# A change to a kernel

A Trainium2 kernel in Tile. Each change is traced through the code before it is run; then its result is given, and at the end why.

## The inputs

From the reference program:

~~~python
D_MODEL = 2048
BATCH = 1
SEQ = 256
DEPTH = 1
SSM_EXPAND = 2
D_INNER = SSM_EXPAND * D_MODEL
SSM_HEAD_DIM = 64
SSM_HEADS = D_INNER // SSM_HEAD_DIM
SSM_GROUPS = 8
SSM_HEADS_PER_GROUP = SSM_HEADS // SSM_GROUPS
SSM_STATE = 128
SSM_CONV = 4
SSM_CHUNK = 256
D_XBC = D_INNER + 2 * SSM_GROUPS * SSM_STATE
ATTN_HEAD_DIM = 128
ATTN_HEADS = D_MODEL // ATTN_HEAD_DIM
D_ATTN = ATTN_HEADS * ATTN_HEAD_DIM
MOBA_BLOCK = 256
MOBA_TOPK = 3
MOBA_QCHUNK = 32
REL_BUCKETS = 32
REL_MAX_DIST = 128
D_FF = 5632
FFN_CONV = 3
EPS = 1e-6
IN_SPLITS = (D_INNER, D_XBC, SSM_HEADS, D_ATTN, D_ATTN, D_ATTN, 2 * D_MODEL)
D_IN_PROJ = sum(IN_SPLITS)
kernel_name = "hybrid_ssd_moba_convffn"
_drawn_inputs = setup_inputs
def setup_inputs(seed: int = 0) -> dict:
    key = jax.random.key(seed)
    ks = jax.random.split(key, 24)
    f32 = jnp.float32
    def nrm(k, shape, scale):
        return jax.random.normal(k, shape, f32) * scale
    dt0 = jnp.exp(jax.random.uniform(ks[5], (DEPTH, SSM_HEADS), f32, math.log(1e-3), math.log(1e-1)))
    return {
        "x": nrm(ks[0], (BATCH, SEQ, D_MODEL), 1.0),
        "attn_norm_w": 1.0 + nrm(ks[1], (DEPTH, D_MODEL), 0.02),
        "w_in": nrm(ks[2], (DEPTH, D_MODEL, D_IN_PROJ), D_MODEL ** -0.5),
        "b_gate": nrm(ks[3], (DEPTH, 2 * D_MODEL), 0.02),
        "ssm_conv_w": nrm(ks[4], (DEPTH, SSM_CONV, D_XBC), SSM_CONV ** -0.5),
        "ssm_conv_b": nrm(ks[6], (DEPTH, D_XBC), 0.02),
        "ssm_dt_bias": dt0 + jnp.log(-jnp.expm1(-dt0)),
        "ssm_a_log": jnp.log(jax.random.uniform(ks[7], (DEPTH, SSM_HEADS), f32, 1.0, 16.0)),
        "ssm_d": 1.0 + nrm(ks[8], (DEPTH, SSM_HEADS), 0.1),
        "ssm_norm_w": 1.0 + nrm(ks[9], (DEPTH, D_INNER), 0.02),
        "q_norm_w": 1.0 + nrm(ks[10], (DEPTH, ATTN_HEAD_DIM), 0.02),
        "k_norm_w": 1.0 + nrm(ks[11], (DEPTH, ATTN_HEAD_DIM), 0.02),
        "rel_bias": nrm(ks[12], (REL_BUCKETS, ATTN_HEADS), 0.5),
        "w_ssm_out": nrm(ks[13], (DEPTH, D_INNER, D_MODEL), D_INNER ** -0.5),
        "w_attn_out": nrm(ks[14], (DEPTH, D_ATTN, D_MODEL), D_ATTN ** -0.5),
        "w_out": nrm(ks[15], (DEPTH, D_MODEL, D_MODEL), D_MODEL ** -0.5),
        "ffn_norm_w": 1.0 + nrm(ks[16], (DEPTH, D_MODEL), 0.02),
        "w_up": nrm(ks[17], (DEPTH, D_MODEL, 2 * D_FF), D_MODEL ** -0.5),
        "ffn_conv_w": nrm(ks[18], (DEPTH, FFN_CONV, 2 * D_FF), FFN_CONV ** -0.5),
        "ffn_conv_b": nrm(ks[19], (DEPTH, 2 * D_FF), 0.02),
        "w_down": nrm(ks[20], (DEPTH, D_FF, D_MODEL), D_FF ** -0.5),
    }
def setup_inputs(seed=0):
    import zlib
    import numpy as np
    out = dict(_drawn_inputs(seed))
    spreads = {}
    factors = {'attn_norm_w': 3.18,
     'b_gate': 8.0,
     'ssm_conv_b': 3.889,
     'ssm_norm_w': 5.463,
     'q_norm_w': 8.0,
     'k_norm_w': 8.0,
     'ffn_norm_w': 4.356,
     'ffn_conv_b': 4.303,
     'ssm_d': 42.442}
    for name, (base, spread) in spreads.items():
        noise = np.random.default_rng([zlib.crc32(name.encode()), seed]).standard_normal(out[name].shape)
        drawn = base * np.exp(spread * noise) if base else spread * noise
        out[name] = __import__('jax').numpy.asarray(drawn.astype(out[name].dtype))
    for name, factor in factors.items():
        out[name] = (out[name] * factor).astype(out[name].dtype)
    return out
~~~

## The kernel

This version passes the check below.

~~~python
import math
import numpy as np
import concourse.bass as bass
import concourse.tile as tile
from concourse import mybir
F32 = mybir.dt.float32
F32R = mybir.dt.float32r
AF = mybir.ActivationFunctionType
ALU = mybir.AluOpType
MUL, ADD, SUB, MAX, MIN = ALU.mult, ALU.add, ALU.subtract, ALU.max, ALU.min
DM, T, DI, G, NS, H, HD, DFF = 2048, 256, 4096, 8, 128, 16, 128, 5632
KT = DM // 128
DXBC = DI + 2 * G * NS
NFF = DFF // 128
EPS = 1e-6
LN_EXP = "natural_log_exp_and_others"
NEG = -1.0e30
REL_BUCKETS, REL_MAX_DIST = 32, 128
_SMALL = {}
def _small_layout():
    off = 0
    for name, n in (("attn_w", 16), ("ffn_w", 16), ("b_gate", 32), ("conv_w", 192), ("conv_b", 48),
                    ("ssm_norm", 32), ("ssm_d", 32), ("qn", 1), ("kn", 1), ("dt_bias", 1), ("a_log", 1),
                    ("fconv_w", 264), ("fconv_b", 88), ("ident", 128), ("tri", 128)):
        _SMALL[name] = (off, n)
        off += n
    return off
NSMALL = _small_layout()
def _onehot():
    u = np.arange(384)
    dist = 255 - u
    n = np.maximum(dist, 0)
    max_exact = REL_BUCKETS // 2
    nf = np.maximum(n, 1).astype(np.float32)
    large = max_exact + (np.log(nf / np.float32(max_exact)) / np.float32(math.log(REL_MAX_DIST / max_exact))
                         * np.float32(REL_BUCKETS - max_exact)).astype(np.int32)
    large = np.minimum(large, REL_BUCKETS - 1)
    b = np.where(n < max_exact, n, large)
    oh = np.zeros((REL_BUCKETS + 1, 384), np.float32)
    oh[b[:256], u[:256]] = 1.0
    oh[REL_BUCKETS, 256:] = 1.0
    return oh
def _cm(w, c0, n):
    k = w.shape[0] // 128
    v = w[:, c0:c0 + n * 128].reshape(k, 128, n, 128).transpose(2, 1, 0, 3)
    return np.ascontiguousarray(v).reshape(n, 128, k * 128)
def _tm(w, c0, n):
    v = w[:, c0:c0 + n * 256].reshape(2, 8, 128, n, 256).transpose(3, 0, 2, 1, 4)
    return np.ascontiguousarray(v).reshape(n * 2, 128, 2048)
def _col(v):
    return v.reshape(-1, 128).T
def host_layout(a):
    x = np.asarray(a["x"])[0]
    w_in = np.asarray(a["w_in"])[0]
    zo, xo = 0, DI
    dto = DI + DXBC
    qo = dto + 64
    ko, vo, go = qo + DM, qo + 2 * DM, qo + 3 * DM
    z, xs = _cm(w_in, zo, 32), _cm(w_in, xo, 32)
    bm, cm = _cm(w_in, xo + DI, 8), _cm(w_in, xo + DI + G * NS, 8)
    wssd = np.stack([np.concatenate([z[4 * g:4 * g + 4], xs[4 * g:4 * g + 4], bm[g:g + 1], cm[g:g + 1]])
                     for g in range(G)])
    wq, wk = _tm(w_in, qo, 8), _tm(w_in, ko, 8)
    wdt = np.ascontiguousarray(w_in[:, dto:dto + 64].reshape(16, 128, 64).transpose(1, 0, 2)).reshape(128, 1024)
    wso = np.asarray(a["w_ssm_out"])[0].reshape(4, 8, 128, 8, 2, 128).transpose(0, 3, 2, 4, 1, 5)
    wd = np.asarray(a["w_down"])[0]
    cw = np.asarray(a["ssm_conv_w"])[0].reshape(4, 48, 128).transpose(2, 1, 0).reshape(128, 192)
    fw = np.asarray(a["ffn_conv_w"])[0].reshape(3, 88, 128).transpose(2, 1, 0).reshape(128, 264)
    parts = {
        "attn_w": _col(np.asarray(a["attn_norm_w"])[0]), "ffn_w": _col(np.asarray(a["ffn_norm_w"])[0]),
        "b_gate": _col(np.asarray(a["b_gate"])[0]), "conv_w": cw, "conv_b": _col(np.asarray(a["ssm_conv_b"])[0]),
        "ssm_norm": _col(np.asarray(a["ssm_norm_w"])[0]),
        "ssm_d": _col(np.repeat(np.asarray(a["ssm_d"])[0], 64)),
        "qn": np.asarray(a["q_norm_w"])[0][:, None], "kn": np.asarray(a["k_norm_w"])[0][:, None],
        "dt_bias": np.tile(np.asarray(a["ssm_dt_bias"])[0], 2)[:, None],
        "a_log": np.tile(np.asarray(a["ssm_a_log"])[0], 2)[:, None],
        "fconv_w": fw, "fconv_b": _col(np.asarray(a["ffn_conv_b"])[0]),
        "ident": np.eye(128, dtype=np.float32), "tri": np.triu(np.ones((128, 128), np.float32)),
    }
    small = np.concatenate([parts[n] for n in _SMALL], axis=1)
    assert small.shape == (128, NSMALL)
    rel = np.concatenate([np.asarray(a["rel_bias"]), np.full((1, H), NEG, np.float32)], axis=0)
    return {
        "xT": np.ascontiguousarray(x.T.reshape(16, 128, T).transpose(1, 0, 2)),
        "small": np.ascontiguousarray(small),
        "rel": np.ascontiguousarray(rel), "onehot": _onehot(),
        "wv": _tm(w_in, vo, 8),
        "wqk": np.ascontiguousarray(np.stack([wq.reshape(8, 2, 128, 2048), wk.reshape(8, 2, 128, 2048)], axis=1)),
        "wga": _cm(w_in, go + DM, 16), "wgs": _cm(w_in, go, 16),
        "wao": _cm(np.asarray(a["w_attn_out"])[0], 0, 16),
        "wdt": wdt, "wssd": wssd,
        "wso": np.ascontiguousarray(wso).reshape(4, 8, 128, 2048),
        "wout": _cm(np.asarray(a["w_out"])[0], 0, 16),
        "wup": _cm(np.asarray(a["w_up"])[0], 0, 88),
        "wd0": _cm(wd[:2048], 0, 16), "wd1": _cm(wd[2048:4096], 0, 16), "wd2": _cm(wd[4096:], 0, 16),
    }
class Spread:
    def __init__(self):
        self.work = []
    def add(self, gen, units):
        self.work.append([list_steps(gen), units])
    def tick(self):
        for w in self.work:
            n = -(-len(w[0]) // max(w[1], 1))
            for f in w[0][:n]:
                for g in (f if isinstance(f, list) else [f]):
                    g()
            w[0] = w[0][n:]
            w[1] -= 1
        self.work = [w for w in self.work if w[0]]
    def flush(self):
        while self.work:
            for w in self.work:
                w[1] = 1
            self.tick()
def list_steps(steps):
    return list(steps)
def build(nc, d, out):
    with tile.TileContext(nc) as tc:
        _body(tc, nc, d, out)
def _body(tc, nc, d, out):
    V, S, PE = nc.vector, nc.scalar, nc.tensor
    import contextlib
    ctx = contextlib.ExitStack()
    base = ctx.enter_context(tc.tile_pool(name="base", bufs=1))
    dram = ctx.enter_context(tc.tile_pool(name="dram", bufs=1, space=bass.MemoryType.DRAM))
    psum = ctx.enter_context(tc.tile_pool(name="psum", bufs=4, space=bass.MemoryType.PSUM))
    def unit(src, n=2048, before=None):
        raw = base.tile([128, 2048], F32, name="wraw", bufs=3)
        if before is None:
            nc.sync.dma_start(raw[:, :n], src)
        parts = []
        for c in range(2):
            hi = base.tile([128, 1024], F32R, name="whi", bufs=3)
            lo = base.tile([128, 1024], F32R, name="wlo", bufs=3)
            m = n // 2 if before is None else n // 4
            for i in range(0, n // 2, m):
                s = slice(c * n // 2 + i, c * n // 2 + i + m)
                if before is not None:
                    nc.sync.dma_start(raw[:, s], src[:, s])
                    before(2 * c + i // m)
                S.activation(hi[:, i:i + m], raw[:, s], AF.Copy)
                V.tensor_tensor(lo[:, i:i + m], raw[:, s], hi[:, i:i + m].bitcast(F32), op=SUB)
            parts.append((hi, lo))
        return parts
    def mm_tile():
        return psum.tile([128, 512], F32, name="mm", bufs=4)
    def c_tile():
        return psum.tile([128, 512], F32, name="cc", bufs=4)
    def cm_chunk(ps, part, xh, xl, k0, nk, first, last):
        hi, lo = part
        for k in range(nk):
            w = hi[:, k * 128:(k + 1) * 128]
            PE.matmul(ps, w, xh[:, k0 + k], start=first and k == 0, stop=False)
            PE.matmul(ps, w, xl[:, k0 + k], start=False, stop=False)
        for k in range(nk):
            PE.matmul(ps, lo[:, k * 128:(k + 1) * 128], xh[:, k0 + k], start=False, stop=last and k == nk - 1)
    def cm_unit(src, xh, xl, nk=16):
        parts = unit(src, nk * 128)
        ps = mm_tile()[:, :T]
        for c in range(2):
            cm_chunk(ps, parts[c], xh, xl, c * nk // 2, nk // 2, c == 0, c == 1)
        return ps
    def mm3(ps, ah, al, bh, bl, first=True, last=True):
        PE.matmul(ps, ah, bh, start=first, stop=False)
        PE.matmul(ps, ah, bl, start=False, stop=False)
        PE.matmul(ps, al, bh, start=False, stop=last)
    small = base.tile([128, NSMALL], F32, name="small")
    aw = base.tile([128, KT], F32, name="aw")
    rx = base.tile([128, 2], F32, name="rx")
    rx2 = base.tile([128, 2, 2], F32, name="rx2")
    base.tile([128, 232], F32, name="pad0")
    nc.sync.dma_start(aw, d["small"][:, _SMALL["attn_w"][0]:_SMALL["attn_w"][0] + KT])
    xs_slot = lambda name: base.tile([128, 8192], F32, name=name, tag="s32", bufs=3)
    def r32(name):
        t = base.tile([128, 2, 16, T], F32R, name=name, tag="s32", bufs=3)
        return t, t[:, 0], t[:, 1]
    _, hph, hpl = r32("hp")
    xt_full = xs_slot("xt")
    xt = xt_full[:, :16 * T].rearrange("p (k t) -> p k t", t=T)
    sq = xt_full[:, 16 * T:].rearrange("p (k t) -> p k t", t=T)
    S.preload_act_table_set(LN_EXP)
    nc.sync.dma_start(xt[:, 0:2], d["xT"][:, 0:2])
    def sm(name, i=0, n=1, rows=slice(0, 128)):
        o, _ = _SMALL[name]
        return small[rows, o + i:o + i + n]
    ident = sm("ident", 0, 128)
    ones = base.tile([128, 128], F32, name="ones")
    nc.gpsimd.memset(ones, 1.0)
    onesr = base.tile([128, 128], F32R, name="onesr")
    nc.gpsimd.memset(onesr.bitcast(F32), 1.0)
    def all_sum(pool, v, out, name, **kw):
        t = pool.tile([128, 2, T], F32R, name=name, **kw)
        S.activation(t[:, 0], v, AF.Copy)
        V.tensor_tensor(t[:, 1], v, t[:, 0].bitcast(F32), op=SUB)
        ps = c_tile()
        PE.matmul(ps.rearrange("p (a t) -> p a t", t=T), onesr, t, start=True, stop=True)
        S.activation(out, ps[:, T:], AF.Copy)
        V.tensor_tensor(out, ps[:, :T], out, op=ADD)
    def hp_split(k):
        S.activation(hph[:, k], xt[:, k], AF.Copy, scale=aw[:, k:k + 1])
        V.scalar_tensor_tensor(hpl[:, k], xt[:, k], aw[:, k:k + 1], hph[:, k].bitcast(F32), op0=MUL, op1=SUB)
    def rsq(pool, v, shape, name, bufs=1):
        return rsq_in(v, pool.tile(shape, F32, name=name + "_l", bufs=bufs),
                      pool.tile(shape, F32, name=name + "_r", bufs=bufs))
    def rsq_in(v, l, r):
        S.activation(l, v, AF.Ln)
        S.activation(r, l, AF.Exp, scale=-0.5)
        V.tensor_tensor(l, r, r, op=MUL)
        V.scalar_tensor_tensor(l, l, -0.5, v, op0=MUL, op1=MUL)
        V.scalar_tensor_tensor(r, l, 1.5, r, op0=ADD, op1=MUL)
        return r
    rb = base.tile([128, T], F32, name="rb")
    base.tile([128, 16], F32, name="pad1")
    def x_squares():
        for c in range(4):
            S.activation(sq[:, 4 * c:4 * c + 4], xt[:, 4 * c:4 * c + 4], AF.Square)
        for c in range(1, 4):
            V.tensor_tensor(sq[:, 0:4], sq[:, 0:4], sq[:, 4 * c:4 * c + 4], op=ADD)
        V.tensor_tensor(sq[:, 0:2], sq[:, 0:2], sq[:, 2:4], op=ADD)
        V.tensor_tensor(sq[:, 0], sq[:, 0], sq[:, 1], op=ADD)
    def x_stats(pool):
        pc = c_tile()
        for tt in range(2):
            PE.matmul(pc[:, tt:tt + 1], sq[:, 0, tt * 128:(tt + 1) * 128], ones[:, 0:1], start=True, stop=True)
        vb = pool.tile([128, T], F32, name="xvb")
        all_sum(pool, sq[:, 0], vb, "xsp")
        v = pool.tile([128, 2], F32, name="xv")
        V.tensor_scalar(v, pc[:, 0:2], 1.0 / DM, EPS, op0=MUL, op1=ADD)
        V.tensor_copy(rx, rsq(pool, v, [128, 2], "xc"))
        V.tensor_tensor(v, rx, rx, op=MUL)
        for h in range(2):
            V.tensor_scalar(rx2[:, :, h], v, 1.0 / HD, None, op0=MUL)
        V.tensor_scalar(vb, vb, 1.0 / DM, EPS, op0=MUL, op1=ADD)
        V.tensor_copy(rb, rsq(pool, vb, [128, T], "xb"))
    attn = contextlib.ExitStack()
    ap = attn.enter_context(tc.tile_pool(name="attn", bufs=1))
    qscale = ap.tile([128, 1], F32, name="qscale")
    brow = dram.tile([H, 384], F32, name="brow")
    brep = dram.tile([H, 128, 384], F32, name="brep")
    def bias_rows():
        rel = ap.tile([REL_BUCKETS + 1, H], F32, name="rel")
        oh = ap.tile([REL_BUCKETS + 1, 384], F32, name="oh")
        nc.gpsimd.dma_start(rel, d["rel"])
        nc.gpsimd.dma_start(oh, d["onehot"])
        pb = c_tile()
        PE.matmul(pb[:H, :384], rel, oh, start=True, stop=True)
        rows = ap.tile([H, 384], F32, name="brows")
        V.tensor_copy(rows, pb[:H, :384])
        nc.gpsimd.dma_start(brow, rows)
        nc.gpsimd.dma_start(brep, bass.AP(tensor=brow.tensor, offset=brow.offset, ap=[[384, H], [0, 128], [1, 384]]))
        V.tensor_scalar(qscale, sm("qn"), HD ** -0.5, None, op0=MUL)
    vt, vh, vl = None, None, None
    def tm_chunk(pst, part, k0, first, last):
        hi, lo = part
        for k in range(4):
            wh = hi[:, k * 256:(k + 1) * 256]
            for tt in range(2):
                ts = slice(tt * 128, (tt + 1) * 128)
                PE.matmul(pst[tt], hph[:, k0 + k, ts], wh, start=first and k == 0, stop=False)
                PE.matmul(pst[tt], hpl[:, k0 + k, ts], wh, start=False, stop=False)
        for k in range(4):
            wl = lo[:, k * 256:(k + 1) * 256]
            for tt in range(2):
                ts = slice(tt * 128, (tt + 1) * 128)
                PE.matmul(pst[tt], hph[:, k0 + k, ts], wl, start=False, stop=last and k == 3)
    def tm_units(srcs, after_unit, before=None, mid=None):
        pst = None
        for u in range(2):
            parts = unit(srcs[u], before=before and (lambda c, u=u: before(u, c)))
            if pst is None:
                pst = [mm_tile()[:, :256] for _ in range(2)]
            for c in range(2):
                tm_chunk(pst, parts[c], u * 8 + c * 4, u == 0 and c == 0, u == 1 and c == 1)
                if mid and u == 1 and c == 0:
                    mid()
            after_unit(u)
        return pst
    vt = base.tile([128, 2, 2, DM], F32R, name="vt", tag="s32", bufs=3)
    vh, vl = vt[:, 0], vt[:, 1]
    def evac(cb, pst):
        cs = slice(cb * 256, (cb + 1) * 256)
        for tt in range(2):
            S.activation(vh[:, tt, cs], pst[tt], AF.Copy, scale=rx[:, tt:tt + 1])
            V.scalar_tensor_tensor(vl[:, tt, cs], pst[tt], rx[:, tt:tt + 1], vh[:, tt, cs].bitcast(F32),
                                   op0=MUL, op1=SUB)
    for cb in range(8):
        def before(u, c):
            k = 8 * u + 2 * c
            if k < 14:
                nc.sync.dma_start(xt[:, k + 2:k + 4], d["xT"][:, k + 2:k + 4])
            hp_split(k)
            hp_split(k + 1)
        def after(u, cb=cb):
            if cb == 1 and u == 0:
                x_squares()
            if cb == 2 and u == 0:
                nc.sync.dma_start(small, d["small"])
            if cb == 4 and u == 0:
                bias_rows()
        pst = tm_units([d["wv"][2 * cb], d["wv"][2 * cb + 1]], after, before if cb == 0 else None,
                       (lambda: x_stats(ap)) if cb == 1 else None)
        if cb == 0:
            evac0 = pst
            continue
        if cb == 1:
            evac(0, evac0)
        evac(cb, pst)
    _, oh_, ol_ = r32("ot")
    pts = []
    for i in range(2):
        pth = ap.tile([128, 512], F32R, name=f"pth{i}")
        ptl = ap.tile([128, 512], F32R, name=f"ptl{i}")
        nc.gpsimd.memset(pth[:, 0:128].bitcast(F32), 0.0)
        nc.gpsimd.memset(ptl[:, 0:128].bitcast(F32), 0.0)
        pts.append((pth, ptl))
    def qk_post(pst, name):
        ss = ap.tile([128, 2, 2], F32, name=name + "ss", bufs=2)
        junk = ap.tile([128, 128], F32, name="junk", bufs=1)
        for tt in range(2):
            for h in range(2):
                S.activation(junk, pst[tt][:, h * 128:(h + 1) * 128], AF.Square, accum_out=ss[:, tt, h:h + 1])
        V.tensor_tensor(ss, ss, rx2, op=MUL)
        V.tensor_scalar(ss, ss, EPS, None, op0=ADD)
        r = rsq(ap, ss, [128, 2, 2], name + "r", bufs=2)
        raw = ap.tile([128, 2, 2, 128], F32, name=name + "n", bufs=1)
        for tt in range(2):
            V.tensor_scalar(r[:, tt], r[:, tt], rx[:, tt:tt + 1], None, op0=MUL)
            for h in range(2):
                V.tensor_scalar(raw[:, tt, h], pst[tt][:, h * 128:(h + 1) * 128], r[:, tt, h:h + 1], None, op0=MUL)
        return raw
    def attn_steps(j, qn, kn):
        st = {}
        steps = []
        def load_bias():
            st["b"] = ap.tile([128, 2, 256], F32, name="bias", bufs=1)
            src = bass.AP(tensor=brep.tensor, offset=brep.offset + 2 * j * 128 * 384 + 127,
                          ap=[[383, 128], [128 * 384, 2], [1, 256]])
            nc.gpsimd.dma_start(st["b"], src)
        def tr(key, n, w):
            def f():
                ps = c_tile()
                for h in range(2):
                    for tt in range(2):
                        PE.transpose(ps[:, h * 256 + tt * 128:h * 256 + (tt + 1) * 128], n[:, tt, h], ident)
                hi = ap.tile([128, 512], F32R, name=key + "h", bufs=1)
                lo = ap.tile([128, 512], F32R, name=key + "l", bufs=1)
                S.activation(hi, ps, AF.Copy, scale=w)
                V.scalar_tensor_tensor(lo, ps, w, hi.bitcast(F32), op0=MUL, op1=SUB)
                st[key] = (hi, lo)
            return f
        def scores(h):
            def f():
                qh, ql = st["q"]
                kh, kl = st["k"]
                ps = c_tile()
                ks = slice(h * 256, (h + 1) * 256)
                for tt in range(2):
                    qs = slice(h * 256 + tt * 128, h * 256 + (tt + 1) * 128)
                    mm3(ps[:, tt * 256:(tt + 1) * 256], qh[:, qs], ql[:, qs], kh[:, ks], kl[:, ks])
                p = ap.tile([128, 384], F32, name="p", bufs=2)
                mx = ap.tile([128, 2], F32, name="mx", bufs=2)
                V.tensor_tensor_reduce(p[:, 0:128], ps[:, 0:128], st["b"][:, h, 128:256], 1.0, -3.0e38, ADD, MAX,
                                       mx[:, 0:1])
                V.tensor_tensor_reduce(p[:, 128:384], ps[:, 256:512], st["b"][:, h], 1.0, -3.0e38, ADD, MAX,
                                       mx[:, 1:2])
                V.tensor_scalar(mx, mx, -1.0, None, op0=MUL)
                st["p", h], st["mx", h] = p, mx
            return f
        def soft(h):
            def f():
                p, mx = st["p", h], st["mx", h]
                sums = ap.tile([128, 2], F32, name="sums", bufs=2)
                S.activation(p[:, 0:128], p[:, 0:128], AF.Exp, bias=mx[:, 0:1], accum_out=sums[:, 0:1])
                S.activation(p[:, 128:384], p[:, 128:384], AF.Exp, bias=mx[:, 1:2], accum_out=sums[:, 1:2])
                V.reciprocal(sums, sums)
                V.tensor_scalar(p[:, 0:128], p[:, 0:128], sums[:, 0:1], None, op0=MUL)
                V.tensor_scalar(p[:, 128:384], p[:, 128:384], sums[:, 1:2], None, op0=MUL)
            return f
        def ptr(h):
            def f():
                p = st["p", h]
                ps = c_tile()
                PE.transpose(ps[:, 128:256], p[:, 256:384], ident)
                PE.transpose(ps[:, 256:384], p[:, 0:128], ident)
                PE.transpose(ps[:, 384:512], p[:, 128:256], ident)
                pth, ptl = pts[h]
                S.activation(pth[:, 128:512], ps[:, 128:512], AF.Copy)
                V.tensor_tensor(ptl[:, 128:512], ps[:, 128:512], pth[:, 128:512].bitcast(F32), op=SUB)
            return f
        def pv(h):
            def f():
                if h == 0:
                    st["o"] = c_tile()
                pth, ptl = pts[h]
                hc = slice((2 * j + h) * 128, (2 * j + h + 1) * 128)
                po = st["o"][:, h * 256:(h + 1) * 256]
                for kt in range(2):
                    ps_ = slice(256, 512) if kt == 0 else slice(0, 256)
                    mm3(po, vh[:, kt, hc], vl[:, kt, hc], pth[:, ps_], ptl[:, ps_], kt == 0, kt == 1)
                if h == 1:
                    o = st["o"].rearrange("p (h t) -> p h t", t=T)
                    S.activation(oh_[:, 2 * j:2 * j + 2], o, AF.Copy)
                    V.tensor_tensor(ol_[:, 2 * j:2 * j + 2], o, oh_[:, 2 * j:2 * j + 2].bitcast(F32), op=SUB)
            return f
        return [[load_bias, tr("q", qn, qscale), tr("k", kn, sm("kn"))], [scores(0), scores(1), soft(0), soft(1)],
                [ptr(0), ptr(1)], [pv(0), pv(1)]]
    sp = Spread()
    for j in range(8):
        qp = tm_units([d["wqk"][j, 0, 0], d["wqk"][j, 0, 1]], lambda u: sp.tick())
        qn = qk_post(qp, "q")
        kp = tm_units([d["wqk"][j, 1, 0], d["wqk"][j, 1, 1]], lambda u: sp.tick())
        kn = qk_post(kp, "k")
        sp.flush()
        sp.add(attn_steps(j, qn, kn), 4)
    ma = [dram.tile([128, T], F32, name=f"ma{i}") for i in range(KT)]
    gs = [dram.tile([128, T], F32, name=f"gs{i}") for i in range(KT)]
    mid = contextlib.ExitStack()
    gpsA = []
    def gate_attn(o):
        pg = cm_unit(d["wga"][o], hph, hpl)
        g = gate_pool.tile([128, T], F32, name="g", bufs=5)
        V.tensor_tensor(g, pg, rb, op=MUL)
        S.activation(g, g, AF.Sigmoid, bias=sm("b_gate", 16 + o))
        return g
    gate_pool = base
    gl = {}
    for o in range(4):
        gl[o] = gate_attn(o)
        sp.tick()
    sp.flush()
    attn.close()
    hnt, hnh, hnl = r32("hn")
    xb = mid.enter_context(tc.tile_pool(name="xb", bufs=1))
    def hn_steps():
        steps = []
        for c in range(4):
            def f(c=c):
                xr = xb.tile([128, 4, T], F32, name="xr", bufs=2)
                S.dma_start(xr, d["xT"][:, 4 * c:4 * c + 4])
                for k in range(4):
                    V.scalar_tensor_tensor(xr[:, k], xr[:, k], sm("attn_w", 4 * c + k), rb, op0=MUL, op1=MUL)
                ks = slice(4 * c, 4 * c + 4)
                S.activation(hnh[:, ks], xr, AF.Copy)
                V.tensor_tensor(hnl[:, ks], xr, hnh[:, ks].bitcast(F32), op=SUB)
            steps.append(f)
        return steps
    sp.add(hn_steps(), 8)
    for o in range(KT):
        if o >= 4:
            gl[o] = gate_attn(o)
            sp.tick()
        po = cm_unit(d["wao"][o], oh_, ol_)
        g = gl.pop(o)
        V.tensor_tensor(g, g, po, op=MUL)
        nc.gpsimd.dma_start(ma[o], g)
        sp.tick()
    sp.flush()
    mid.close()
    ssd = contextlib.ExitStack()
    sd = ssd.enter_context(tc.tile_pool(name="ssd", bufs=1))
    slotA = xs_slot("slotA")
    yacc = slotA[:, :KT * T].rearrange("p (k t) -> p k t", t=T)
    pre = [slotA[:, KT * T:KT * T + 10 * T].rearrange("p (k t) -> p k t", t=T),
           sd.tile([128, 10, T], F32, name="pre1")]
    yt = base.tile([128, 2, 2, 8, T], F32R, name="yt", tag="s32", bufs=3)
    o = (KT + 10) * T
    comb = slotA[:, o:o + T]
    acol = slotA[:, o + T:o + 2 * T].rearrange("p (a b) -> p a b", b=128)
    yz = slotA[:, o + 2 * T:o + 6 * T].rearrange("p (k t) -> p k t", t=T)
    acs = dram.tile([64, T], F32, name="acs")
    na = sd.tile([128, 1], F32, name="na")
    def dt_unit():
        raw = base.tile([128, 2048], F32, name="wraw", bufs=3)
        nc.sync.dma_start(raw[:, :1024], d["wdt"])
        rv = raw[:, :1024].rearrange("p (k c) -> p k c", c=64)
        ps = mm_tile()[:, :T]
        for c in range(2):
            w = base.tile([128, 1024], F32R, name="whi", bufs=3).rearrange("p (k a c) -> p k a c", a=2, c=64)
            ks = slice(8 * c, 8 * c + 8)
            S.activation(w[:, :, 0], rv[:, ks], AF.Copy)
            V.tensor_tensor(w[:, :, 1], rv[:, ks], w[:, :, 0].bitcast(F32), op=SUB)
            for k in range(8):
                wk = w[:, k].rearrange("p a c -> p (a c)")
                PE.matmul(ps, wk, hnh[:, 8 * c + k], start=c == 0 and k == 0, stop=False)
                PE.matmul(ps, wk, hnl[:, 8 * c + k], start=False, stop=c == 1 and k == 7)
        return ps
    def dt_steps(ps):
        w = sd.tile([128, 3, T], F32, name="dtw", tag="m", bufs=2)[0:64]
        v, e, s = w[:, 0], w[:, 1], w[:, 2]
        q = sd.tile([128, T], F32, name="dtq", tag="xf", bufs=2)[0:64]
        V.tensor_scalar(v, ps[0:64], sm("dt_bias")[0:64], None, op0=ADD)
        V.tensor_tensor(v, ps[64:128], v, op=ADD)
        V.tensor_scalar(e, v, -1.0, None, op0=MUL)
        V.tensor_tensor(e, e, v, op=MIN)
        S.activation(e, e, AF.Exp)
        S.activation(na, sm("a_log"), AF.Exp)
        V.tensor_scalar(na, na, -1.0, None, op0=MUL)
        V.tensor_scalar(s, e, 2.0, None, op0=ADD)
        V.reciprocal(s, s)
        V.tensor_tensor(e, e, s, op=MUL)
        V.tensor_tensor(s, e, e, op=MUL)
        V.tensor_scalar(q, s, 1.0 / 17, None, op0=MUL)
        for k in range(7, 0, -1):
            V.scalar_tensor_tensor(q, q, 1.0 / (2 * k + 1), s, op0=ADD, op1=MUL)
        V.scalar_tensor_tensor(q, q, 1.0, e, op0=ADD, op1=MUL)
        V.tensor_scalar(q, q, 2.0, None, op0=MUL)
        V.scalar_tensor_tensor(v, v, 0.0, q, op0=MAX, op1=ADD)
        V.tensor_copy(comb[64:128], v)
        V.tensor_scalar(e, v, na[0:64], None, op0=MUL)
        V.memset(q, 1.0)
        V.tensor_tensor_scan(comb[0:64], q, e, 0.0, MUL, ADD)
        nc.gpsimd.dma_start(acs, comb[0:64])
    def dt_cols():
        pc = c_tile()
        for tt in range(2):
            PE.transpose(pc[:, tt * 128:(tt + 1) * 128], comb[:, tt * 128:(tt + 1) * 128], ident)
        V.tensor_copy(acol, pc[:, 0:256].rearrange("p (a b) -> p a b", b=128))
    def group_units(g):
        pr = pre[g % 2]
        for i in range(10):
            ps = cm_unit(d["wssd"][g, i], hnh, hnl)
            if i < 4:
                S.activation(pr[:, i], ps, AF.Copy)
            else:
                ti = 4 * g + i - 4 if i < 8 else (32 + g if i == 8 else 40 + g)
                acc = pr[:, i]
                S.activation(acc, ps, AF.Identity, scale=sm("conv_w", 4 * ti + 3), bias=sm("conv_b", ti))
                for k in (2, 1, 0):
                    sh = 3 - k
                    V.scalar_tensor_tensor(acc[:, sh:], ps[:, :T - sh], sm("conv_w", 4 * ti + k), acc[:, sh:],
                                           op0=MUL, op1=ADD)
            yield i
    def core_steps(g):
        pr = pre[g % 2]
        st = {}
        steps = []
        def silu():
            last = S.activation(pr, pr, AF.Silu)
            with tc.issue_after(last.ins):
                S.preload_act_table_set(LN_EXP)
            bh = sd.tile([128, 2, T], F32R, name="bch")
            bl = sd.tile([128, 2, T], F32R, name="bcl")
            S.activation(bh, pr[:, 8:10], AF.Copy)
            V.tensor_tensor(bl, pr[:, 8:10], bh.bitcast(F32), op=SUB)
            st["b"] = (bh, bl)
        def bc():
            bh, bl = st["b"]
            ps = c_tile()
            for s in range(2):
                ss = slice(s * 128, (s + 1) * 128)
                mm3(ps[:, s * 256:(s + 1) * 256], bh[:, 0, ss], bl[:, 0, ss], bh[:, 1], bl[:, 1])
            cb = sd.tile([128, 384], F32, name="cb")
            V.tensor_tensor(cb[:, 0:128], ps[:, 0:128], sm("tri", 0, 128), op=MUL)
            V.tensor_copy(cb[:, 128:256], ps[:, 128:256])
            V.tensor_tensor(cb[:, 256:384], ps[:, 384:512], sm("tri", 0, 128), op=MUL)
            st["cb"] = cb
            st["xh"] = sd.tile([128, 2, 512], F32R, name="xh")
            st["xl"] = sd.tile([128, 2, 512], F32R, name="xl")
        def xtr(s):
            def f():
                ps = c_tile()
                for i in range(4):
                    PE.transpose(ps[:, i * 128:(i + 1) * 128], pr[:, 4 + i, s * 128:(s + 1) * 128], ident)
                xf = sd.tile([128, 8, 64], F32, name="xf", bufs=2)
                dtc = acol[:, s, 64 + 8 * g:72 + 8 * g]
                V.tensor_tensor(xf, ps.rearrange("p (h c) -> p h c", c=64),
                                dtc[:, :, None].to_broadcast([128, 8, 64]), op=MUL)
                xff = xf.rearrange("p h c -> p (h c)")
                S.activation(st["xh"][:, s], xff, AF.Copy)
                V.tensor_tensor(st["xl"][:, s], xff, st["xh"][:, s].bitcast(F32), op=SUB)
            return f
        def load_a(p):
            ab = sd.tile([128, 2, T], F32, name="ab", bufs=2)
            h0 = 8 * g + 2 * p
            nc.gpsimd.dma_start(ab, bass.AP(tensor=acs.tensor, offset=acs.offset + h0 * T,
                                            ap=[[0, 128], [T, 2], [1, T]]))
            st["ab", p] = ab
        def dec(p):
            def f():
                if p == 0:
                    load_a(0)
                if p < 3:
                    load_a(p + 1)
                ab = st.pop(("ab", p))
                h0 = 8 * g + 2 * p
                m = sd.tile([128, 768], F32, name="m", bufs=2)
                for h in range(2):
                    V.tensor_scalar(m[:, h * 256:(h + 1) * 256], ab[:, h], acol[:, 0, h0 + h:h0 + h + 1], 0.0,
                                    op0=SUB, op1=MIN)
                    V.tensor_scalar(m[:, 512 + h * 128:640 + h * 128], ab[:, h, 128:256],
                                    acol[:, 1, h0 + h:h0 + h + 1], 0.0, op0=SUB, op1=MIN)
                S.activation(m, m, AF.Exp)
                m0 = m[:, 0:512].rearrange("p (h t) -> p h t", t=256)
                m1 = m[:, 512:768].rearrange("p (h t) -> p h t", t=128)
                V.tensor_tensor(m0, m0, st["cb"][:, None, 0:256].to_broadcast([128, 2, 256]), op=MUL)
                V.tensor_tensor(m1, m1, st["cb"][:, None, 256:384].to_broadcast([128, 2, 128]), op=MUL)
                mh = sd.tile([128, 768], F32R, name="mh", bufs=2)
                ml = sd.tile([128, 768], F32R, name="ml", bufs=2)
                S.activation(mh, m, AF.Copy)
                V.tensor_tensor(ml, m, mh.bitcast(F32), op=SUB)
                st["m", p] = (mh, ml)
            return f
        def ydot(p):
            def f():
                mh, ml = st.pop(("m", p))
                xh, xl = st["xh"], st["xl"]
                cs = slice(p * 128, (p + 1) * 128)
                ps = c_tile()
                mm3(ps, xh[:, 0, cs], xl[:, 0, cs], mh[:, 0:512], ml[:, 0:512], True, False)
                po = ps.rearrange("p (h t) -> p h t", t=256)[:, :, 128:256]
                m1 = lambda a: a[:, 512:768].rearrange("p (h t) -> p h t", t=128)
                mm3(po, xh[:, 1, cs], xl[:, 1, cs], m1(mh), m1(ml), False, True)
                for h in range(2):
                    rs = slice(h * 64, (h + 1) * 64)
                    V.scalar_tensor_tensor(yz[rs, p], pr[rs, 4 + p], sm("ssm_d", 4 * g + p, 1, rs),
                                           ps[rs, h * 256:(h + 1) * 256], op0=MUL, op1=ADD)
                V.tensor_tensor(yz[:, p], yz[:, p], pr[:, p], op=MUL)
            return f
        def norm1():
            sqt, sq2 = [sd.tile([128, 2, T], F32, name=f"sqt{i}", tag="xf", bufs=2) for i in range(2)]
            S.activation(sqt, yz[:, 0:2], AF.Square)
            S.activation(sq2, yz[:, 2:4], AF.Square)
            V.tensor_tensor(sqt, sqt, sq2, op=ADD)
            V.tensor_tensor(sqt[:, 0], sqt[:, 0], sqt[:, 1], op=ADD)
            st["sq"] = sqt
        def norm1b():
            w = sd.tile([128, 3, T], F32, name="nw", tag="m", bufs=2)
            all_sum(sd, st["sq"][:, 0], w[:, 0], "nsp", tag="cb")
            V.tensor_scalar(w[:, 0], w[:, 0], 1.0 / 512, EPS, op0=MUL, op1=ADD)
            st["r"] = rsq_in(w[:, 0], w[:, 1], w[:, 2])
        def norm2():
            r = st["r"]
            for i in range(4):
                V.scalar_tensor_tensor(yz[:, i], yz[:, i], sm("ssm_norm", 4 * g + i), r, op0=MUL, op1=MUL)
            o = 4 * (g % 2)
            b = (g // 2) % 2
            yh = yt[:, b, 0, o:o + 4]
            S.activation(yh, yz, AF.Copy)
            V.tensor_tensor(yt[:, b, 1, o:o + 4], yz, yh.bitcast(F32), op=SUB)
        steps = [silu, [bc, xtr(0), xtr(1)], dec(0), dec(1), ydot(0), dec(2), ydot(1), dec(3), ydot(2), ydot(3),
                 norm1, norm1b, norm2]
        return steps
    def out_unit(q, u, done):
        parts = unit(d["wso"][q, u])
        yh, yl = yt[:, q % 2, 0], yt[:, q % 2, 1]
        for c in range(2):
            o = 2 * u + c
            ps = mm_tile()[:, :T]
            cm_chunk(ps, parts[c], yh, yl, 0, 8, True, True)
            done(o, ps)
    def acc_done(q):
        def f(o, ps):
            if q == 0:
                S.activation(yacc[:, o], ps, AF.Copy)
            else:
                V.tensor_tensor(yacc[:, o], ps, yacc[:, o], op=ADD)
        return f
    def gate_ssm(o):
        pg = cm_unit(d["wgs"][o], hnh, hnl)
        g = gate_pool.tile([128, T], F32, name="g", bufs=5)
        S.activation(g, pg, AF.Sigmoid, bias=sm("b_gate", o))
        nc.gpsimd.dma_start(gs[o], g)
    dt_steps(dt_unit())
    go = 0
    for step in range(9):
        if step < 8:
            for i in group_units(step):
                if step == 0 and i == 3:
                    dt_cols()
                sp.tick()
        outs = [(((step - 3) // 2), ((step - 3) % 2) * 4 + u) for u in range(4)] if step >= 3 else []
        ng = {1: 4, 2: 4, 8: 8}.get(step, 0)
        for _ in range(ng):
            gate_ssm(go)
            go += 1
            sp.tick()
        for q, u in outs:
            out_unit(q, u, acc_done(q))
            sp.tick()
        sp.flush()
        if step < 8:
            nu = 14
            if step == 7:
                nu = 10
            sp.add(core_steps(step), nu)
    _, mh_, ml_ = r32("mt")
    def merge(o, ps):
        g = gate_pool.tile([128, T], F32, name="g", bufs=5)
        a = gate_pool.tile([128, T], F32, name="g", bufs=5)
        nc.gpsimd.dma_start(g, gs[o])
        nc.gpsimd.dma_start(a, ma[o])
        V.tensor_tensor(yacc[:, o], ps, yacc[:, o], op=ADD)
        V.tensor_tensor(yacc[:, o], yacc[:, o], g, op=MUL)
        V.tensor_tensor(a, yacc[:, o], a, op=ADD)
        S.activation(mh_[:, o], a, AF.Copy)
        V.tensor_tensor(ml_[:, o], a, mh_[:, o].bitcast(F32), op=SUB)
    for u in range(8):
        out_unit(3, u, merge)
    ssd.close()
    fctx = contextlib.ExitStack()
    fp = fctx.enter_context(tc.tile_pool(name="ffn", bufs=1))
    x1f = xs_slot("x1")
    x1 = x1f[:, :KT * T].rearrange("p (k t) -> p k t", t=T)
    for c in range(4):
        S.dma_start(x1[:, 4 * c:4 * c + 4], d["xT"][:, 4 * c:4 * c + 4])
    _, fh, fl = r32("fh")
    ssum = fp.tile([128, T], F32, name="ssum")
    for o in range(KT):
        ps = cm_unit(d["wout"][o], mh_, ml_)
        V.tensor_tensor(x1[:, o], ps, x1[:, o], op=ADD)
        S.activation(fh[:, o], x1[:, o], AF.Copy, scale=sm("ffn_w", o))
        V.scalar_tensor_tensor(fl[:, o], x1[:, o], sm("ffn_w", o), fh[:, o].bitcast(F32), op0=MUL, op1=SUB)
        if o == 0:
            S.activation(ssum, x1[:, o], AF.Square)
        else:
            t = fp.tile([128, T], F32, name="sqx", bufs=2)
            S.activation(t, x1[:, o], AF.Square)
            V.tensor_tensor(ssum, ssum, t, op=ADD)
    all_sum(fp, ssum, ssum, "ssp")
    V.tensor_scalar(ssum, ssum, 1.0 / DM, EPS, op0=MUL, op1=ADD)
    fr = rsq(fp, ssum, [128, T], "fr")
    thirds = [(0, 16), (16, 16), (32, 12)]
    wd = ["wd0", "wd1", "wd2"]
    acts = []
    def up(th):
        f0, n = thirds[th]
        if th == 1:
            at = fp.tile([128, 2, 16, T], F32R, name="a2")
        else:
            at = base.tile([128, 2, 16, T], F32R, name=f"a{th}", tag="s32", bufs=3)
        for i in range(n):
            cv = []
            for half in range(2):
                ti = half * NFF + f0 + i
                ps = cm_unit(d["wup"][ti], fh, fl)
                u = fp.tile([128, T], F32, name="u", bufs=2)
                V.tensor_tensor(u, ps, fr, op=MUL)
                c = fp.tile([128, T], F32, name=f"c{half}", bufs=2)
                S.activation(c, u, AF.Identity, scale=sm("fconv_w", 3 * ti + 2), bias=sm("fconv_b", ti))
                for k in (1, 0):
                    sh = 2 - k
                    V.scalar_tensor_tensor(c[:, sh:], u[:, :T - sh], sm("fconv_w", 3 * ti + k), c[:, sh:],
                                           op0=MUL, op1=ADD)
                cv.append(c)
            S.activation(cv[0], cv[0], AF.Silu)
            V.tensor_tensor(cv[0], cv[0], cv[1], op=MUL)
            S.activation(at[:, 0, i], cv[0], AF.Copy)
            V.tensor_tensor(at[:, 1, i], cv[0], at[:, 0, i].bitcast(F32), op=SUB)
        acts.append(at)
    def down(th):
        at = acts[th]
        n = thirds[th][1]
        for o in range(KT):
            ps = cm_unit(d[wd[th]][o], at[:, 0], at[:, 1], n)
            V.tensor_tensor(x1[:, o], ps, x1[:, o], op=ADD)
            if th == 2:
                S.dma_start(out[o], x1[:, o])
    up(0)
    up(1)
    down(0)
    up(2)
    down(1)
    down(2)
    fctx.close()
    ctx.close()
OUT_SHAPE = (KT, 128, T)
def make(arrays):
    import concourse.bacc as bacc
    nc = bacc.Bacc("TRN2", target_bir_lowering=False, num_devices=1)
    d = {n: nc.dram_tensor(n, a.shape, F32, kind="ExternalInput").ap() for n, a in arrays.items()}
    out = nc.dram_tensor("out", OUT_SHAPE, F32, kind="ExternalOutput").ap()
    build(nc, d, out)
    return nc
def kernel(**inputs):
    from concourse.bass_utils import run_bass_kernel_spmd as run
    arrays = host_layout(inputs)
    nc = make(arrays)
    r = run(nc, [arrays], core_ids=[0])
    o = r.results[0]["out"]
    return np.ascontiguousarray(o.reshape(DM, T).T)[None]
~~~

## The check

Each version is built for the chip and then run in the instruction-level simulator with its race detector on. The run must end, and the outputs must be finite and agree with the reference within bounds. A version can fail by a data race, a semaphore race, a deadlock, NaN or inf, wrong values, a read of memory that it has not written, or a refusal by the build. The simulator fills memory that was never written with NaN and refuses most reads of bytes that still belong to an earlier tile. Tile gives a tile its slot at its first write; tiles of one tag take their slots in the order in which the code first writes them, while other ready work may be reordered; a deadlock over slots is found when the kernel is built.

## Change 1, to the kernel above

~~~diff
--- before.py
+++ after.py
@@ -45,8 +45,8 @@
     v = w[:, c0:c0 + n * 128].reshape(k, 128, n, 128).transpose(2, 1, 0, 3)
     return np.ascontiguousarray(v).reshape(n, 128, k * 128)
 def _tm(w, c0, n):
-    v = w[:, c0:c0 + n * 256].reshape(2, 8, 128, n, 256).transpose(3, 0, 2, 1, 4)
-    return np.ascontiguousarray(v).reshape(n * 2, 128, 2048)
+    v = w[:, c0:c0 + n * 512].reshape(4, 4, 128, n, 512).transpose(3, 0, 2, 1, 4)
+    return np.ascontiguousarray(v).reshape(n, 4, 128, 2048)
 def _col(v):
     return v.reshape(-1, 128).T
 def host_layout(a):
@@ -60,7 +60,7 @@
     bm, cm = _cm(w_in, xo + DI, 8), _cm(w_in, xo + DI + G * NS, 8)
     wssd = np.stack([np.concatenate([z[4 * g:4 * g + 4], xs[4 * g:4 * g + 4], bm[g:g + 1], cm[g:g + 1]])
                      for g in range(G)])
-    wq, wk = _tm(w_in, qo, 8), _tm(w_in, ko, 8)
+    wq, wk = _tm(w_in, qo, 4), _tm(w_in, ko, 4)
     wdt = np.ascontiguousarray(w_in[:, dto:dto + 64].reshape(16, 128, 64).transpose(1, 0, 2)).reshape(128, 1024)
     wso = np.asarray(a["w_ssm_out"])[0].reshape(4, 8, 128, 8, 2, 128).transpose(0, 3, 2, 4, 1, 5)
     wd = np.asarray(a["w_down"])[0]
@@ -84,8 +84,8 @@
         "xT": np.ascontiguousarray(x.T.reshape(16, 128, T).transpose(1, 0, 2)),
         "small": np.ascontiguousarray(small),
         "rel": np.ascontiguousarray(rel), "onehot": _onehot(),
-        "wv": _tm(w_in, vo, 8),
-        "wqk": np.ascontiguousarray(np.stack([wq.reshape(8, 2, 128, 2048), wk.reshape(8, 2, 128, 2048)], axis=1)),
+        "wv": _tm(w_in, vo, 4),
+        "wqk": np.ascontiguousarray(np.stack([wq, wk], axis=1)),
         "wga": _cm(w_in, go + DM, 16), "wgs": _cm(w_in, go, 16),
         "wao": _cm(np.asarray(a["w_attn_out"])[0], 0, 16),
         "wdt": wdt, "wssd": wssd,
@@ -168,7 +168,7 @@
     small = base.tile([128, NSMALL], F32, name="small")
     aw = base.tile([128, KT], F32, name="aw")
     rx = base.tile([128, 2], F32, name="rx")
-    rx2 = base.tile([128, 2, 2], F32, name="rx2")
+    rx2 = base.tile([128, 2, 4], F32, name="rx2")
     base.tile([128, 232], F32, name="pad0")
     nc.sync.dma_start(aw, d["small"][:, _SMALL["attn_w"][0]:_SMALL["attn_w"][0] + KT])
     xs_slot = lambda name: base.tile([128, 8192], F32, name=name, tag="s32", bufs=3)
@@ -229,7 +229,7 @@
         V.tensor_scalar(v, pc[:, 0:2], 1.0 / DM, EPS, op0=MUL, op1=ADD)
         V.tensor_copy(rx, rsq(pool, v, [128, 2], "xc"))
         V.tensor_tensor(v, rx, rx, op=MUL)
-        for h in range(2):
+        for h in range(4):
             V.tensor_scalar(rx2[:, :, h], v, 1.0 / HD, None, op0=MUL)
         V.tensor_scalar(vb, vb, 1.0 / DM, EPS, op0=MUL, op1=ADD)
         V.tensor_copy(rb, rsq(pool, vb, [128, T], "xb"))
@@ -253,53 +253,50 @@
     vt, vh, vl = None, None, None
     def tm_chunk(pst, part, k0, first, last):
         hi, lo = part
-        for k in range(4):
-            wh = hi[:, k * 256:(k + 1) * 256]
+        for k in range(2):
+            wh = hi[:, k * 512:(k + 1) * 512]
             for tt in range(2):
                 ts = slice(tt * 128, (tt + 1) * 128)
                 PE.matmul(pst[tt], hph[:, k0 + k, ts], wh, start=first and k == 0, stop=False)
                 PE.matmul(pst[tt], hpl[:, k0 + k, ts], wh, start=False, stop=False)
-        for k in range(4):
-            wl = lo[:, k * 256:(k + 1) * 256]
+        for k in range(2):
+            wl = lo[:, k * 512:(k + 1) * 512]
             for tt in range(2):
                 ts = slice(tt * 128, (tt + 1) * 128)
-                PE.matmul(pst[tt], hph[:, k0 + k, ts], wl, start=False, stop=last and k == 3)
+                PE.matmul(pst[tt], hph[:, k0 + k, ts], wl, start=False, stop=last and k == 1)
     def tm_units(srcs, after_unit, before=None, mid=None):
         pst = None
-        for u in range(2):
-            parts = unit(srcs[u], before=before and (lambda c, u=u: before(u, c)))
+        for u in range(4):
+            parts = unit(srcs[u], before=before and (lambda c, u=u: before(4 * u + c)))
             if pst is None:
-                pst = [mm_tile()[:, :256] for _ in range(2)]
+                pst = [mm_tile() for _ in range(2)]
             for c in range(2):
-                tm_chunk(pst, parts[c], u * 8 + c * 4, u == 0 and c == 0, u == 1 and c == 1)
-                if mid and u == 1 and c == 0:
+                tm_chunk(pst, parts[c], u * 4 + c * 2, u == 0 and c == 0, u == 3 and c == 1)
+                if mid and u == 2 and c == 0:
                     mid()
             after_unit(u)
         return pst
     vt = base.tile([128, 2, 2, DM], F32R, name="vt", tag="s32", bufs=3)
     vh, vl = vt[:, 0], vt[:, 1]
     def evac(cb, pst):
-        cs = slice(cb * 256, (cb + 1) * 256)
+        cs = slice(cb * 512, (cb + 1) * 512)
         for tt in range(2):
             S.activation(vh[:, tt, cs], pst[tt], AF.Copy, scale=rx[:, tt:tt + 1])
             V.scalar_tensor_tensor(vl[:, tt, cs], pst[tt], rx[:, tt:tt + 1], vh[:, tt, cs].bitcast(F32),
                                    op0=MUL, op1=SUB)
-    for cb in range(8):
-        def before(u, c):
-            k = 8 * u + 2 * c
-            if k < 14:
+    for cb in range(3):
+        def before(k):
+            if k % 2 == 0 and k < 14:
                 nc.sync.dma_start(xt[:, k + 2:k + 4], d["xT"][:, k + 2:k + 4])
             hp_split(k)
-            hp_split(k + 1)
         def after(u, cb=cb):
             if cb == 1 and u == 0:
                 x_squares()
+            if cb == 1 and u == 2:
+                nc.sync.dma_start(small, d["small"])
             if cb == 2 and u == 0:
-                nc.sync.dma_start(small, d["small"])
-            if cb == 4 and u == 0:
                 bias_rows()
-        pst = tm_units([d["wv"][2 * cb], d["wv"][2 * cb + 1]], after, before if cb == 0 else None,
-                       (lambda: x_stats(ap)) if cb == 1 else None)
+        pst = tm_units(d["wv"][cb], after, before if cb == 0 else None, (lambda: x_stats(ap)) if cb == 1 else None)
         if cb == 0:
             evac0 = pst
             continue
@@ -315,18 +312,18 @@
         nc.gpsimd.memset(ptl[:, 0:128].bitcast(F32), 0.0)
         pts.append((pth, ptl))
     def qk_post(pst, name):
-        ss = ap.tile([128, 2, 2], F32, name=name + "ss", bufs=2)
+        ss = ap.tile([128, 2, 4], F32, name=name + "ss", bufs=2)
         junk = ap.tile([128, 128], F32, name="junk", bufs=1)
         for tt in range(2):
-            for h in range(2):
+            for h in range(4):
                 S.activation(junk, pst[tt][:, h * 128:(h + 1) * 128], AF.Square, accum_out=ss[:, tt, h:h + 1])
         V.tensor_tensor(ss, ss, rx2, op=MUL)
         V.tensor_scalar(ss, ss, EPS, None, op0=ADD)
-        r = rsq(ap, ss, [128, 2, 2], name + "r", bufs=2)
-        raw = ap.tile([128, 2, 2, 128], F32, name=name + "n", bufs=1)
+        r = rsq(ap, ss, [128, 2, 4], name + "r", bufs=2)
+        raw = ap.tile([128, 2, 4, 128], F32, name=name + "n", bufs=1)
         for tt in range(2):
             V.tensor_scalar(r[:, tt], r[:, tt], rx[:, tt:tt + 1], None, op0=MUL)
-            for h in range(2):
+            for h in range(4):
                 V.tensor_scalar(raw[:, tt, h], pst[tt][:, h * 128:(h + 1) * 128], r[:, tt, h:h + 1], None, op0=MUL)
         return raw
     def attn_steps(j, qn, kn):
@@ -342,7 +339,7 @@
                 ps = c_tile()
                 for h in range(2):
                     for tt in range(2):
-                        PE.transpose(ps[:, h * 256 + tt * 128:h * 256 + (tt + 1) * 128], n[:, tt, h], ident)
+                        PE.transpose(ps[:, h * 256 + tt * 128:h * 256 + (tt + 1) * 128], n[:, tt, 2 * (j % 2) + h], ident)
                 hi = ap.tile([128, 512], F32R, name=key + "h", bufs=1)
                 lo = ap.tile([128, 512], F32R, name=key + "l", bufs=1)
                 S.activation(hi, ps, AF.Copy, scale=w)
@@ -406,13 +403,16 @@
         return [[load_bias, tr("q", qn, qscale), tr("k", kn, sm("kn"))], [scores(0), scores(1), soft(0), soft(1)],
                 [ptr(0), ptr(1)], [pv(0), pv(1)]]
     sp = Spread()
-    for j in range(8):
-        qp = tm_units([d["wqk"][j, 0, 0], d["wqk"][j, 0, 1]], lambda u: sp.tick())
+    tick = lambda u: sp.tick()
+    for b in range(4):
+        qp = tm_units(d["wqk"][b, 0], tick)
         qn = qk_post(qp, "q")
-        kp = tm_units([d["wqk"][j, 1, 0], d["wqk"][j, 1, 1]], lambda u: sp.tick())
+        kp = tm_units(d["wqk"][b, 1], tick)
         kn = qk_post(kp, "k")
         sp.flush()
-        sp.add(attn_steps(j, qn, kn), 4)
+        s0, s1 = attn_steps(2 * b, qn, kn), attn_steps(2 * b + 1, qn, kn)
+        sp.add(s0[:3] + s1[:1] + s0[3:] + s1[1:], 8)
+    evac(3, tm_units(d["wv"][3], tick))
     ma = [dram.tile([128, T], F32, name=f"ma{i}") for i in range(KT)]
     gs = [dram.tile([128, T], F32, name=f"gs{i}") for i in range(KT)]
     mid = contextlib.ExitStack()
~~~

### Trace

1. The hunks in order.
- `_tm`: columns in blocks of 512, rows as 4 units x 4 k-tiles x 128; result `[n, 4, 128, 2048]`.
- `host_layout`: `wq`, `wk`, `wv` use n = 4; `wqk` becomes `stack([wq, wk], axis=1)`.
- `rx2`: `[128, 2, 4]`, filled by `range(4)` in `x_stats`.
- `tm_chunk`/`tm_units`: 512-wide weights, 2 k-tiles per chunk, 4 units, whole PSUM bank per `pst` tile; `mid` at u == 2.
- `evac`: 512 columns. V loop: `range(3)`; `before(k)` per single k; `small` and `bias_rows` triggers moved.
- `qk_post`: four heads; tiles `qn`, `kn` double in size.
- `tr`: head index `2 * (j % 2) + h`.
- Attention loop: 4 blocks, two `j` interleaved into 8 steps; `evac(3, ...)` follows the loop.

2. Do host layout and consumer agree? `reshape(4, 4, 128, n, 512).transpose(3, 0, 2, 1, 4)` gives (n, u, p, k, col), with row = u*512 + k*128 + p. Unit u holds k-tiles 4u..4u+3, each 512 columns of `raw`. Part c takes raw columns c*1024..c*1024+1023, so local tiles 2c and 2c+1. `tm_chunk(pst, parts[c], u * 4 + c * 2, ...)` reads `hph[:, k0 + k]`: u=0,c=0 gives 0,1; u=2,c=1 gives 10,11; u=3,c=1 gives 14,15. All 16 tiles are met once. `stack(axis=1)` gives (4, 2, 4, 128, 2048); `d["wqk"][b, 0]` leaves `[4, 128, 2048]` and `srcs[u]` gives `[128, 2048]`. These agree.

3. Accumulation flags: `start` is true only for u=0,c=0,k=0, on the `hph`/`wh` product for each tt; `stop` only for u=3,c=1,k=1 on `wl`. Each `pst[tt]` is its own `[128, 512]` fp32 tile, 2048 bytes, exactly one bank. The Trainium skill's PSUM page bounds one matmul output to one bank, 512 fp32 columns, so N = 512 is legal. The start of one tile clears only its own bank. `x_stats` at u=2 writes `cc` tiles, in other banks. Closed.

4. First V block: does `hp_split(k)` always find `xt[:, k]`? `unit` has m = 512, i = 0, 512, and calls `before(2 * c + i // m)` = 0..3; the lambda adds 4u, so k runs 0..15. `xt[:, 0:2]` is loaded in advance. k=0 loads 2:4, k=2 loads 4:6, k=6 loads 8:10, k=12 loads 14:16; k=14 loads none. Each k is loaded before its split, and each split is written before the `tm_chunk` of its unit. All of `xt` is written before `x_squares` at cb=1,u=0, and `x_squares` precedes `x_stats` at cb=1,u=2,c=0.

5. Is `small` read before its load? Its DMA is traced at cb=1 after u=2. The `x_stats` lines use `aw`-free data, `ones` and `onesr`, no `sm`. The first `sm` read is `sm("qn")` in `bias_rows` at cb=2,u=0, later. `rx` is written in `x_stats`, before `evac(0, evac0)` at the end of cb=1. Closed.

6. PSUM slots for `mm`, 4 buffers: cb=0 takes two, cb=1 takes two while `evac0` is held; that is four. `evac(0)` needs `rx`, which depends on PE matmuls queued inside cb=1's stream into `cc` tiles; nothing there waits for a fifth `mm`. cb=2's first write waits for `evac(0)`, whose producers are earlier in every queue. No cycle forms. In the attention loop q takes two and k two, each read by `qk_post` before the next q's tiles need them.

7. The riskiest part: V's last block comes after the loop, yet heads 12..15 read columns 1536..2047. `pv` reads `vh[:, kt, hc]` with `hc` starting at (2j+h)*128. j=5,h=1 ends at 1536, inside cb=2. j=6 starts at 1536, which only `evac(3, ...)` writes. Is `pv` of j=6 traced before it? The step list is `s0[:3] + s1[:1] + s0[3:] + s1[1:]`: s0.0, s0.1, s0.2, s1.0, s0.3, s1.1, s1.2, s1.3, with 8 units. Each tick takes ceil(8/8) = 1, then 7/7, and so on. For b=3 the add is followed by `tm_units(d["wv"][3], tick)`, four ticks: s0.0, s0.1, s0.2, s1.0. The argument is evaluated first, then `evac(3)` writes. The `pv` of j=6 (s0.3) runs at the tick after gate o=0. The remaining three run after o=1..3, all before `attn.close()`. So each read follows its write.

8. Single-buffered tiles in the interleaving. `qn` (bufs=1) of block b is read by s0.0 and s1.0. In block b+1 the q `tm_units` makes four ticks, so s1.0 is traced before `qk_post(qp)` writes the new `qn`; `kn` is later still. `bias`, `qh`, `ql`, `kh`, `kl` are written by s0.0, read by s0.1, rewritten by s1.0, read by s1.1; `st` is a separate dict per j. `pth`/`ptl` are written by s0.2, read by s0.3, rewritten by s1.2. `p` has two buffers, written at s0.1, read at s0.2, rewritten at s1.1. Tag order equals use order, so no slot wait points forward.

9. Head mapping: block b covers columns 512b, heads 4b..4b+3. j=2b uses indices 0, 1; j=2b+1 uses 2, 3; global heads are 2j and 2j+1, matching `hc`, the bias offset and `oh_[:, 2 * j:2 * j + 2]`. `ss`, `rx2` and `r` are all `[128, 2, 4]`, and every h of `rx2` is written.

10. `s32` slots: `hp`, `xt`, `vt`, then `ot` in `xt`'s slot, first written by `pv` of j=0 long after `x_stats`. `hp` now also serves V's last block, but the `wga` units read it later anyway. `hn` comes after `sp.flush()`, hence after the last `vt` read. Closed.

11. Space: `qn` and `kn` add 4096 bytes to `attn`. Base is about 159.7 KB (s32 98304, wraw 24576, whi and wlo 24576, g 5120, rest about 7.1 KB); `attn` is now about 39.1 KB. -total, about 198.8 KB, is below about 212,800 bytes by some 14 KB.

12. Weighing: no fault was met. The riskiest new access is the read of V columns 1536..2047 by `pv` of j=6, closed by the step order with four ticks inside `evac(3, tm_units(d["wv"][3], tick))`. The forecast is a pass.

Verdict before the run: it passes the check (chance of passing: 93 in 100).

### Result

The version passed the check. It also gave the right result on a Trainium2 chip.

## Why change 1 passed

A near version read memory that it had not written, or went out of bounds:

~~~text
RuntimeError: Attempt to read data for sbuf tensor vt_85 (id: 16) accessed memory that's uninitialized
~~~

From that version to this one:

~~~diff
--- before.py
+++ after.py
@@ -411,5 +411,6 @@
         kn = qk_post(kp, "k")
         sp.flush()
-        sp.add(attn_steps(2 * b, qn, kn) + attn_steps(2 * b + 1, qn, kn), 8)
+        s0, s1 = attn_steps(2 * b, qn, kn), attn_steps(2 * b + 1, qn, kn)
+        sp.add(s0[:3] + s1[:1] + s0[3:] + s1[1:], 8)
     evac(3, tm_units(d["wv"][3], tick))
     ma = [dram.tile([128, T], F32, name=f"ma{i}") for i in range(KT)]
~~~

The place that could most easily break is V columns 1536 to 2047. They are now written only by `evac(3, tm_units(d["wv"][3], tick))`, after the attention loop. `pv` of j=6 reads them, since `hc` starts at (2·6+0)·128 = 1536.

Arguments are evaluated before the call, so the four ticks inside that `tm_units` trace their steps before `evac` writes. Eight steps over eight units give one step per tick.

With `s0[:3] + s1[:1] + s0[3:] + s1[1:]` the four ticks take `s0`'s load and transposes, its scores and softmax, its `ptr`, and then `s1`'s load and transposes. Only `s0[3]`, the two `pv` calls of j=6, and `s1[3]`, those of j=7, read those columns; `s0[3]` is the earlier, and it comes at the next tick, in the `gate_attn` loop, after `evac(3, ...)`.

The near version adds `attn_steps(2 * b, qn, kn) + attn_steps(2 * b + 1, qn, kn)`, so its fourth tick is `pv` of j=6, ahead of the write. Its message, a read of uninitialized `vt_85`, fits this. The message names the tile but not the reader; in the code, apart from `evac`, `pv` alone reads `vt`, and in that order only `pv` of j=6 is traced ahead of a write that it needs. The rule comes from the code: a read traced before its only write has no earlier write to depend on. The check's refusal of a read of memory that the kernel has not written exposes it. A chip run of the near version: not run.

The trace in hindsight. The forecast was right. Step 7 decided it: it ran the tick arithmetic, saw that the argument is evaluated before `evac`, and put `pv` of j=6 after `evac(3, ...)`. The near version's message confirms that this order is what matters. Step 8 checked the price of the interleaving: `s1[0]` of a block, the last reader of `qn` and `kn`, is traced at the fourth tick, before the next `qk_post`.

Recounted in bytes without padding, base is about 159.6 KB and attn about 38.9 KB, which leaves the margin of some 14 KB that step 11 gives. The pass settles that space fits, that four `mm` slots suffice and that the relaid weights match their reader.

To carry over. When a write is moved behind work that a tick scheduler feeds, count the ticks taken while the write's arguments are evaluated and list which steps they trace; no step reading the late columns may be among them.
